# A change to a kernel

A Trainium2 kernel in raw Bass. Each change is traced through the code before it is run; then its result is given, and at the end why.

## The inputs

From the reference program:

~~~python
D_MODEL = 1024
BATCH = 1
SEQ = 512
DEPTH = 2
HEAD_DIM = 64
N_HEADS_A = 8
N_HEADS_B = 8
N_KV_HEADS_B = 2
DILATED_BRANCHES = ((128, 1), (512, 4), (2048, 16))
WINDOW_B = 128
REL_BUCKETS = 32
REL_MAX_DIST = 1024
N_REL_HEADS = N_HEADS_A + N_HEADS_B
D_ATTN_IN = (3 * N_HEADS_A + N_HEADS_B + 2 * N_KV_HEADS_B) * HEAD_DIM
D_ATTN_OUT = (N_HEADS_A + N_HEADS_B) * HEAD_DIM
RWKV_HEAD = 64
RWKV_HEADS = D_MODEL // RWKV_HEAD
DECAY_LORA = 64
AAA_LORA = 64
GATE_LORA = 128
D_FF = 4 * D_MODEL
N_ATTN_LAYERS = (DEPTH + 1) // 2
N_RWKV_LAYERS = DEPTH // 2
NORM_EPS = 1e-6
GN_EPS = 64e-5
NEG_INF = -1e30
F32 = jnp.float32
DEPTH_2 = 1
PLE_DIM = 256
S5_WIDTH = 512
S5_GROUP = 16
S5_GROUPS = S5_WIDTH // S5_GROUP
S5_STATE = 64
S5_DT_MIN = 1e-3
S5_DT_MAX = 1e-1
LRU_WIDTH = 1280
LRU_HEADS = 10
LRU_HEAD_DIM = LRU_WIDTH // LRU_HEADS
LRU_C = 8.0
CONV_WIDTH = 4
IN_COLS = 2 * S5_WIDTH + 2 * LRU_WIDTH + 2 * D_MODEL
_drawn_inputs = setup_inputs
def setup_inputs(seed=0):
    out = dict(first_inputs(seed))
    for name, value in second_inputs(seed + 1).items():
        if name != "x":
            out[name + "_2"] = value
    return out
def setup_inputs(seed=0):
    import zlib
    import numpy as np
    out = dict(_drawn_inputs(seed))
    spreads = {}
    factors = {'attn_sink': 8.0,
     'rk_gn_b': 4.613,
     'rk_w1': 5.709,
     'rk_w2': 6.013,
     's5_a_re_2': 64.0,
     's5_a_im_2': 37.576,
     's5_log_dt_2': 45.056,
     's5_b_re_2': 52.864,
     's5_b_im_2': 54.632,
     's5_c_re_2': 52.768,
     's5_c_im_2': 51.952,
     'conv_b_2': 5.697,
     'lru_b_a_2': 44.761,
     'lru_b_x_2': 8.0,
     'g_post_2': 2.849}
    for name, (base, spread) in spreads.items():
        noise = np.random.default_rng([zlib.crc32(name.encode()), seed]).standard_normal(out[name].shape)
        drawn = base * np.exp(spread * noise) if base else spread * noise
        out[name] = __import__('jax').numpy.asarray(drawn.astype(out[name].dtype))
    for name, factor in factors.items():
        out[name] = (out[name] * factor).astype(out[name].dtype)
    return out
~~~

## The kernel

This version passes the check below. Parts that the changes do not touch are left out, as marked.

~~~python
from contextlib import ExitStack
import numpy as np
import concourse.bass as bass
from concourse import mybir
P = 128
SEQ = 512
D = 1024
DT = D // P
FF = 4 * D
FT = FF // P
HEAD = 64
NORM_EPS = 1e-6
# ... lines 13 to 15 left out
UPB = 8
RING = 4
AHEAD = 2
BLOCK = UPB * P
CH = 64
# ... lines 21 to 24 left out
XT = S5W // P
LRUW = 1280
LT = LRUW // P
# ... lines 28 to 35 left out
SINK_W = 3 * P + SEQ
SINK_AT = 4
PAD = SEQ + 2
# ... lines 39 to 52 left out
SPLIT = {"qk", "v", "attn_out", "w_in", "up0a", "down0a", "up0b", "down0b", "up1a", "down1a", "up1b", "down1b"}
def plan():
    first_block, first_tile, last_tile, split_count = {}, {}, [], []
    tile = split = 0
    for name, n, k in DENSE:
        first_block[name], first_tile[name] = len(last_tile), tile
        units = n * k
        for b in range(-(-units // UPB)):
# ... lines 61 to 63 left out
            split_count.append(split)
        tile += n
    return first_block, first_tile, last_tile, split_count
FIRST_BLOCK, FIRST_TILE, LAST_TILE, SPLIT_COUNT = plan()
SHAPE = {name: (n, k) for name, n, k in DENSE}
NBLOCKS = len(LAST_TILE)
# ... lines 70 to 75 stand in the diff
    return XT - 1 + 3 * p
def s5_out_after(p):
    return XT + 4 + 3 * p
# ... lines 79 to 96 left out
def constants():
# ... lines 98 to 107 left out
    row, col = np.arange(CH)[:, None], np.arange(CH)[None, :]
    def both(m):
        return np.concatenate([m, m], axis=0)
    def level(rows_first, l):
        w = 1 << l
        same = (row // (2 * w)) == (col // (2 * w))
        low, high = (row, col) if rows_first else (col, row)
# ... lines 115 to 136 left out
def program(nc, t, out):
    ctx = ExitStack()
    with ctx:
        def sb(name, width):
            return ctx.enter_context(nc.sbuf_tensor(name, [P, width], F32))
        sems = {}
        def sem(name):
            if name not in sems:
                sems[name] = ctx.enter_context(nc.semaphore(name))
            return sems[name]
        def rounded(name, buf, width, first=0, dtype=F32R):
            return nc.alloc_sbuf_tensor_at(name, [P, width], dtype, offset=nc.lookup_mloc(buf).addr + 4 * first)
        ring = sb("ring", RING * BLOCK)
        ring_lo = rounded("ring_lo", ring, RING * BLOCK)
        ring_hi = ctx.enter_context(nc.sbuf_tensor("ring_hi", [P, RING * BLOCK], F32R))
# ... lines 152 to 157 left out
        rstd = sb("rstd", SEQ)
# ... lines 159 to 163 left out
        lines_dram = nc.dram_tensor("bias_lines", [16, 2 * SEQ], F32)
# ... lines 165 to 177 left out
        def bank(b, width=SEQ):
            return ps[:, b * SEQ:b * SEQ + width]
        def tile(buf, i):
            return buf[:, bass.ts(i, SEQ)]
        def u_tile(i, shift=0):
            return u[:, bass.ds(i * PAD + 1 + shift, SEQ)]
        def u_lo_tile(i):
            return u_lo[:, bass.ds(i * PAD + 1, SEQ)]
        def col(name, i=0):
            return cols[:, bass.ds(COLS[name] + i, 1)]
        def const(name, i=0, width=P):
            return consts[:, CONSTS[name] + i * width:CONSTS[name] + (i + 1) * width]
        def square_tile(n, x):
            return u_tile(x) if n % 2 else sq[:, x % 2 * SEQ:(x % 2 + 1) * SEQ]
# ... lines 192 to 200 left out
        def derived(at, n=1):
            return der[:, at:at + n]
        wbuf = take(DT * SEQ)
# ... lines 204 to 215 left out
        attn_u_hi = take_rounded("attn_u_hi", DT * SEQ)
# ... lines 217 to 222 left out
        mid, mid_lo, mid_hi = take_parts("mid", FT // 2 * SEQ)
        mlp_u_hi = take_rounded("mlp_u_hi", DT * SEQ)
        relu = [take(SEQ) for _ in range(2)]
# ... lines 226 to 228 left out
        rT = wbuf
        kk = take(DT * SEQ)
        kTr = take(DT * SEQ)
# ... lines 232 to 244 left out
        R = [{name: spare.pop(0) for name in SCORES} for _ in range(2)]
# ... lines 246 to 270 left out
        in_u_hi = rounded("in_u_hi", arena, DT * SEQ)
# ... lines 272 to 309 left out
        y_ready, y_taken = sem("y_ready"), sem("y_taken")
        landed = [sem(f"weights_landed_{s}") for s in range(RING)]
        block = ctx.enter_context(nc.Block())
        @block.sync
        def _(sp):
# ... lines 315 to 348 left out
            def load_bias(i, half):
                for e in range(2):
                    head = i * 2 + e if half == 0 else i + 8 + 4 * e
                    src = bass.AP(lines_dram, head * (2 * SEQ), [[1, P], [1, SINK_W]])
# ... lines 353 to 371 left out
            b0, t0 = FIRST_BLOCK["w_in"], FIRST_TILE["w_in"]
            stream(FIRST_BLOCK["o"], b0 + RING)
            sp.wait_ge(y_ready, t0)
            sp.wait_ge(sem("sq_used"), 9 * DT)
# ... lines 376 to 383 left out
            for n in range(RING, len(IN_TILES)):
# ... lines 385 to 387 left out
                sp.wait_ge(y_ready, LAST_TILE[b0 + n - RING])
                slot = (b0 + n) % RING
                sp.dma_start(ring[:, slot * BLOCK:(slot + 1) * BLOCK], t["wall"][b0 + n]).then_inc(landed[slot], 16)
            assert loads == ST
# ... lines 392 to 426 stand in the diff
                if steps == 1:
                    step(0)
                else:
# ... lines 430 to 444 stand in the diff
                mm = nc.tensor.matmul(bank(5 + half)[0:16, :], rel_sb, onehot[:, half * SEQ:(half + 1) * SEQ],
# ... lines 446 to 453 stand in the diff
                    i, half, qi, _ = unit(n)
                    if m >= 2:
                        pe.wait_ge(sem("s_biased"), n - 3)
                    rows, (first, end) = slice(e * HEAD, (e + 1) * HEAD), key_blocks(n)
                    keys = (i if half == 0 else 4) * SEQ
# ... lines 459 to 470 left out
            def values(m):
                i, half, qi, _ = unit(2 * m)
                first, end = key_blocks(2 * m)
# ... lines 474 to 476 left out
                    pe.wait_ge(sem("attn_split"), idx - 1)
                for x in range(first, end):
                    for e in range(2):
                        at = x * 640 + (i * P if half == 0 else 512) + e * HEAD
                        mm = nc.tensor.matmul(bank(6 + half)[e * HEAD:(e + 1) * HEAD, qi * P:(qi + 1) * P],
# ... lines 482 to 487 left out
            t0, b0 = FIRST_TILE["v"], FIRST_BLOCK["qk"]
            for j in range(5):
                pe.wait_ge(y_taken, t0 + j - 1)
                first = SHAPE["qk"][0] * DT + j * DT
                b = b0 + first // UPB
                pe.wait_ge(sem("weights_split"), SPLIT_COUNT[b])
                for tok in range(4):
                    for x in range(DT):
                        at = (b % RING) * BLOCK + x * P
                        y = bank((t0 + j) % 2)[:, tok * P:(tok + 1) * P]
                        high = attn_u_hi[:, x * SEQ + tok * P:x * SEQ + (tok + 1) * P]
                        low = u_lo[:, x * PAD + 1 + tok * P:x * PAD + 1 + (tok + 1) * P]
                        w_hi, w_lo = ring_hi[:, at:at + P], ring_lo[:, at:at + P]
                        nc.tensor.matmul(y, high, w_hi, start=x == 0, stop=False)
                        nc.tensor.matmul(y, high, w_lo, start=False, stop=False)
                        mm = nc.tensor.matmul(y, low, w_hi, start=False, stop=x == DT - 1)
                mm.then_inc(y_ready, 1)
            pe.wait_ge(y_taken, FIRST_TILE["attn_out"])
            scores(1)
            for m in range(UNITS // 2):
# ... lines 508 to 510 left out
                turn(2 * m + 1)
                if m >= 1:
# ... lines 513 to 530 stand in the diff
                    pe.wait_ge(sem("kk_clamped"), x - 1)
                nc.tensor.matmul(bank(6 + x % 2), const("head_sum"), sq[:, x % 2 * SEQ:(x % 2 + 1) * SEQ],
                                 start=True, stop=True).then_inc(sem("kk_summed"), 1)
            for m, name in enumerate(["lora_w", "lora_a", "lora_g", "r", "k", "rv"]):
# ... lines 535 to 543 left out
            def each(out, a, alone):
                pe.nop(nofuse=True)
                for c in range(NCH):
                    for e in range(2):
                        rows, at = slice(e * HEAD, (e + 1) * HEAD), slice(c * CH, (c + 1) * CH)
                        mm = nc.tensor.matmul(out[rows, at], a[:, at], alone[e][:, at], start=True, stop=True)
                return mm
            def each_turned(out, a):
                for at in range(0, SEQ, P):
                    mm = nc.tensor.transpose(out[:, at:at + P], a[:, at:at + P], const("ident"))
                return mm
            A, B, C, O = [[bank(4 * d + x) for d in range(2)] for x in range(4)]
# ... lines 556 to 581 left out
            def pair(parity, n, prev, nxt):
                F = feats[parity]
# ... lines 584 to 586 left out
                    each(A[d], F[d]["be"], R[d]["al_alone"]).then_inc(sem("scores_ready"), 1)
# ... lines 588 to 604 left out
                    each(A[d], F[d]["be"], R[d]["ro_alone"]).then_inc(sem("scores_ready"), 1)
# ... lines 606 to 611 left out
                    each_turned(B[d], F[d]["be"]).then_inc(sem("scores_ready"), 1)
# ... lines 613 to 633 left out
                        each(B[d], R[d]["TT"], R[d]["X_alone"]).then_inc(sem("dt_ready"), 1)
# ... lines 635 to 648 left out
                for j in range(NCH):
# ... lines 650 to 694 left out
                    for d in range(2):
# ... lines 696 to 700 left out
                        if j < NCH - 1:
                            for e in range(2):
                                rows = slice(e * HEAD, (e + 1) * HEAD)
                                mm = nc.tensor.matmul(C[d][rows, 0:CH], F[d]["be"][:, at], u_alone[d][e],
                                                      start=False, stop=True)
                            mm.then_inc(sem("s_ready_rw"), 1)
                        for e in range(2):
                            rows = slice(e * HEAD, (e + 1) * HEAD)
                            mm = nc.tensor.matmul(O[d][rows, at], u_alone[d][e], R[d]["Mb"][:, at],
# ... lines 710 to 718 left out
            first, last = (lambda per, c=0: c), (lambda per, c=0: (DT - 1) * per + c)
            for step in range(3):
                hidden_out(first, step)
            pe.wait_ge(sem("z_taken"), 6)
            over_pairs(pe, pair)
            out_means(last, feats[(DT - 1) % 2])
# ... lines 725 to 734 stand in the diff
                else:
                    pe.wait_ge(sem("s5_in_taken"), 4 * p)
                pe.wait_ge(y_taken, FIRST_TILE["w_in"] + p // 2 + 1)
                for x in range(2):
                    for j in (2 * p, 2 * p + 1):
                        m, rows = j // 4, slice(j % 4 * 32, j % 4 * 32 + 32)
                        mm = nc.tensor.matmul(bank(2 + 2 * (j % 2) + x), s5b[rows, (2 * m + x) * P:(2 * m + x + 1) * P],
                                              tile(s5x, m)[rows, :], start=True, stop=True)
                mm.then_inc(sem("s5_in"), 1)
            def s5_out(p):
# ... lines 745 to 748 left out
                for n in range(4):
                    for j in (2 * p, 2 * p + 1):
# ... lines 751 to 754 left out
                        mm = nc.tensor.matmul(bank(6 + m % 2)[rows, :], w, v, start=n == 0, stop=n == 3)
                mm.then_inc(sem("s5_out"), 1)
            def s5_slot(n):
                for p in range(S5_PAIRS):
                    if s5_out_after(p) == n:
                        s5_out(p)
# ... lines 761 to 767 stand in the diff
                if n % UPB == 0:
                    b = b0 + n // UPB
                    pe.wait_ge(landed[b % RING], 16 * (b // RING + 1))
                at = ((b0 + n // UPB) % RING) * BLOCK + n % UPB * P
                pe.wait_ge(sem("conv_ready"), n // 2 + 1)
                nc.tensor.matmul(bank((t0 + n) % 2), ring[:, at:at + P], conv[n // 2], start=True, stop=True
                                 ).then_inc(y_ready, 1)
            dense("glu", lambda x: tile(s5x, x),
                  rhs_ready=lambda j, x: pe.wait_ge(sem("gelu_ready"), x + 1) if j == 0 else None)
            dense("w_bs", lambda x: tile(s5g, x),
                  rhs_ready=lambda j, x: pe.wait_ge(sem("s5_gated"), x + 1) if j == 0 else None)
# ... lines 779 to 786 stand in the diff
                  rhs_ready=lambda j, x: pe.wait_ge(sem("h_ready"), 4 * DT + x + 1) if j == 0 else None)
        @block.scalar
        def _(act):
            def squares(n, x, src):
                if n % 2 == 0 and x >= 2:
                    act.wait_ge(sem("sq_used"), DT * n + x - 1)
                nc.scalar.activation(square_tile(n, x), src, ACT.Square).then_inc(sem("sq_ready"), 1)
            def split_high(b, i=0, step=0):
                slot = slice(b % RING * BLOCK, (b % RING + 1) * BLOCK)
                act.wait_ge(landed[b % RING], i * (16 * step // RING) + 16 * (b // RING + 1))
# ... lines 797 to 808 stand in the diff
                    if n == 0:
# ... lines 810 to 815 stand in the diff
                for x in range(DT):
                    if splits and x + AHEAD < DT:
                        split_high(FIRST_BLOCK[name] + x + AHEAD)
                    act.wait_ge(y_ready, FIRST_TILE[name] + x + 1)
                    squares(n, x, bank((FIRST_TILE[name] + x) % 2))
                    nc.scalar.activation(tile(dst, x), bank((FIRST_TILE[name] + x) % 2), ACT.Copy).then_inc(y_taken, 1)
# ... lines 822 to 831 left out
            nc.scalar.activation(tmp(0), derived(X_, ST), ACT.Tanh, scale=0.5).then_inc(sem("s5_exp"), 1)
            nc.scalar.activation(tmp(1), derived(TH_, ST), ACT.Sin).then_inc(sem("s5_exp"), 1)
            nc.scalar.activation(tmp(2), derived(TH_, ST), ACT.Sin, scale=0.5).then_inc(sem("s5_exp"), 1)
            act.wait_ge(sem("lam_abs"), 1)
            nc.scalar.activation(tmp(10)[:, 0:LT], tmp(9)[:, 0:LT], ACT.Exp, scale=-1.0).then_inc(sem("lam_exp"), 1)
# ... lines 837 to 847 stand in the diff
            for x in range(5):
                split_high(DT + x + AHEAD)
                take_tile("qk", DT + x, tile(kT, x))
            for x in range(5):
                split_high(DT + 5 + x + AHEAD)
                take_tile("v", x, vtok.rearrange("p (t n) -> p t n", t=4)[:, :, x * P:(x + 1) * P])
            def exponent(n):
                i, half, qi, e = unit(n)
# ... lines 856 to 887 left out
            def turn_table(j):
# ... lines 889 to 893 left out
                nc.scalar.activation(c, a, ACT.Sin, scale=TWO_PI / 2).then_inc(sem("table_step"), 1)
                nc.scalar.activation(sn, a, ACT.Sin, scale=TWO_PI).then_inc(sem("table_step"), 1)
                act.wait_ge(sem("table_step"), 4 * j + 1)
                nc.scalar.activation(c, c, ACT.Square).then_inc(sem("table_step"), 1)
                act.wait_ge(sem("table_step"), 4 * j + 3)
                nc.scalar.activation(c, c, ACT.Copy, scale=-2.0, bias=1.0).then_inc(sem("table_step"), 1)
# ... lines 900 to 919 stand in the diff
                            if half == 0 or b < b0 + 2 * DT:
                                split_high(b)
                        if half == 0:
                            act.wait_ge(y_ready, t0 + x + 1)
                            nc.scalar.activation(tile(wbuf, x), bank((t0 + x) % 2), ACT.Copy).then_inc(y_taken, 1)
# ... lines 925 to 932 left out
            pre_norm(4)
            act.wait_ge(sem("mu_ready"), 1)
            for m, c in enumerate([1, 4, 5, 0, 2, 3]):
                if m >= 2:
                    name = ["lora_w", "lora_a", "lora_g", "r"][m - 2]
# ... lines 938 to 944 stand in the diff
                if m == 0:
                    continue
# ... lines 947 to 956 left out
            for x in range(DT):
# ... lines 958 to 960 left out
                nc.scalar.activation(sq[:, x % 2 * SEQ:(x % 2 + 1) * SEQ], tile(kTr, x), ACT.Square,
                                     scale=col("k_k", x)).then_inc(sem("kk_squared"), 1)
# ... lines 963 to 1003 left out
                    nc.scalar.activation(F[d]["be"], F[d]["al"], ACT.Square).then_inc(sem("o_squared"), 1)
# ... lines 1005 to 1009 left out
            def pair(parity, n, prev, nxt):
                F, G = feats[parity], feats[1 - parity]
# ... lines 1012 to 1060 left out
            first, last = (lambda per, c=0: c), (lambda per, c=0: (DT - 1) * per + c)
            for step in range(3):
                features(first, feats[0], step)
            for d in range(2):
                decays(first, feats[0], d)
            for k in range(4):
                spread(first, feats[0], k)
            over_pairs(act, pair)
            out_squares(last, feats[(DT - 1) % 2])
# ... lines 1070 to 1082 stand in the diff
                if name == "s5x":
                    nc.scalar.activation(tile(s5x, x), src, ACT.Copy).then_inc(y_taken, 1)
                elif name == "lrux":
                    nc.scalar.activation(lrux[:, x * LPAD + CONV - 1:(x + 1) * LPAD], src, ACT.Copy).then_inc(y_taken, 1)
                elif name in ("gs", "gl"):
                    nc.scalar.activation(tile(gs if name == "gs" else gl, x), src, ACT.Sigmoid).then_inc(y_taken, 1)
# ... lines 1089 to 1146 left out
        def _(dve):
            V_ = nc.vector
            steps = [0]
            def mark(ins):
                steps[0] += 1
                ins.then_inc(sem("param_step"), 1)
# ... lines 1153 to 1173 stand in the diff
                at = slice(half * SEQ, (half + 1) * SEQ)
                V_.tensor_tensor(line_sb[:, at], bank(5 + half)[0:16, :], line_const[:, at], ALU.add
# ... lines 1176 to 1180 left out
            TT, TS, STT = V_.tensor_tensor, V_.tensor_scalar, V_.scalar_tensor_tensor
# ... lines 1182 to 1248 left out
            link(TT(mu0, cs("mu_prev", 6 * DT), cs("mu_next", 6 * DT), ALU.add))
            TS(mu0, mu0, -1.0, 1.0, ALU.mult, ALU.add).then_inc(sem("mu_ready"), 1)
# ... lines 1251 to 1258 stand in the diff
                dve.wait_ge(sem("s_ready"), n + 1)
                if qi == 0:
                    dve.wait_ge(sem(f"bias_landed_{2 * half + e}"), 16 * (i + 1))
# ... lines 1262 to 1276 left out
            def output_low(idx):
                at = idx // 2 + idx % 2 * 4
                dve.wait_ge(sem("attn_high"), idx + 1)
                TT(by_block(tile(attnT_lo, at)), head_output(idx), by_block(tile(attnT_hi, at).bitcast(F32)), ALU.subtract
                   ).then_inc(sem("attn_split"), 1)
            for n in range(UNITS):
                biased(n)
                if n >= 1:
                    weights(n - 1)
                if n % 8 == 5 and n >= 8:
# ... lines 1287 to 1293 stand in the diff
                    dve.wait_ge(sem("table_step"), 4 * (j - 2) + 2)
                iota = const("iota", 0, SEQ)
                link(TS(a, iota, der[:, PHH + j:PHH + j + 1], None, ALU.mult))
                link(TS(b, a, ROUND, -ROUND, ALU.add, ALU.add))
                link(TT(a, a, b, ALU.subtract))
                link(STT(out=a, in0=iota, scalar=der[:, PHL + j:PHL + j + 1], in1=a, op0=ALU.mult, op1=ALU.add))
# ... lines 1300 to 1316 stand in the diff
                t0 = FIRST_TILE[f"down{n}b"]
                for x in range(DT):
                    dve.wait_ge(y_ready, t0 + x + 1)
                    TT(tile(wbuf, x), tile(wbuf, x), bank((t0 + x) % 2), ALU.add).then_inc(y_taken, 1)
# ... lines 1321 to 1327 stand in the diff
                    dve.wait_ge(sem("mix_started"), m * DT + x + 1)
                    STT(out=tile(mixb[m % 2], x), in0=u_tile(x, -1), scalar=col("mu_prev", c * DT + x),
# ... lines 1330 to 1349 left out
            def features(n, F, ends_at, step):
                if step == 0:
                    for d in range(2):
                        r = F[d]
                        dve.wait_ge(sem("z_taken"), n(6, 1 + d))
                        src, dst = (r["al"], r["ro"]) if d == 0 else (r["al"][:, ::-1], r["ro"][:, ::-1])
# ... lines 1356 to 1404 left out
            def pair(parity, n, prev, nxt):
                F, G = feats[parity], feats[1 - parity]
# ... lines 1407 to 1474 left out
            first, last = (lambda per, c=0: c), (lambda per, c=0: (DT - 1) * per + c)
            for step in range(4):
                features(first, feats[0], p_end[0], step)
            over_pairs(dve, pair)
            out_centered(last, feats[(DT - 1) % 2])
# ... lines 1480 to 1489 stand in the diff
                    return lrux[:, x * LPAD + n:x * LPAD + n + SEQ]
                part = conv_sum[x % 2]
                dve.wait_ge(y_taken, t0 + XT + x + 1)
                link(TS(part, tap(0), col("conv_w", x), col("conv_b", x), ALU.mult, ALU.add))
# ... lines 1494 to 1575 left out
        def _(pool):
            G = nc.gpsimd
            up = u[:, :].rearrange("p (t n) -> p t n", t=DT)
            G.memset(up[:, :, 0:1], 0.0).then_inc(sem("pads_zeroed"), 1)
            G.memset(up[:, :, PAD - 1:PAD], 0.0).then_inc(sem("pads_zeroed"), 1)
            def split_low(b, i=0, step=0):
                slot = slice(b % RING * BLOCK, (b % RING + 1) * BLOCK)
                pool.wait_ge(sem("weights_high"), i * step + SPLIT_COUNT[b])
                G.tensor_tensor(ring_lo[:, slot], ring[:, slot], ring_hi[:, slot].bitcast(F32), ALU.subtract
                                ).then_inc(sem("weights_split"), 1)
            def split_stream(first, end):
                assert (end - first) % RING == 0
# ... lines 1588 to 1597 stand in the diff
            for i in range(4):
                if i:
                    pool.wait_ge(sem("p_ready"), 16 * i)
                for r in range(4):
                    head = i + 4 * (r % 2)
# ... lines 1603 to 1611 stand in the diff
                G.tensor_copy(v_st, pair_tile(vTr, n)).then_inc(sem("v_staged"), 1)
            for a in alone_a + alone_b + [v_alone]:
                for e in range(2):
                    G.memset(a[e], 0.0).then_inc(sem("alone_zeroed"), 1)
# ... lines 1616 to 1622 left out
                        G.tensor_tensor(r["be"], r["be"], pair_tile(kk, n), ALU.mult).then_inc(sem("rate_kk"), 1)
# ... lines 1624 to 1626 left out
                        G.tensor_tensor(r["be"], r["be"], r["ka"], ALU.mult).then_inc(sem("be_ready"), 1)
# ... lines 1628 to 1642 left out
                    G.tensor_tensor(chunks(R[d]["TT"]), chunks(R[d]["L"]), mask("level", d * LEVELS), ALU.mult
                                    ).then_inc(sem("tt_masked"), 1)
                for d in range(2):
                    pool.wait_ge(sem("tt_masked"), n(2, d + 1))
                    G.tensor_tensor(chunks(R[d]["TT"]), chunks(R[d]["TT"]), eye, ALU.add).then_inc(sem("tt_started"), 1)
# ... lines 1648 to 1657 left out
            first = lambda per, c=0: c
            stage_v(first)
# ... lines 1660 to 1668 stand in the diff
            for x in range(LT):
                pool.wait_ge(y_taken, FIRST_TILE["lru"] + 2 * x + 2)
                G.tensor_tensor(conv[x], conv[x], i_t[x % 2], ALU.mult).then_inc(sem("lru_in"), 1)
# ... lines 1672 to 1678 stand in the diff
def units(w):
    k, n = w.shape
# ... lines 1681 to 1685 left out
def lay_out(**inputs):
# ... lines 1687 to 1691 left out
    qk = np.concatenate([wi[:, 0:na], wi[:, 3 * na:4 * na][:, order], wi[:, na:2 * na], wi[:, 4 * na:4 * na + P]], axis=1)
# ... lines 1693 to 1698 left out
    w_in = units(a["w_in_2"][0])
# ... lines 1700 to 1705 left out
    half = FF // 2
    for n in range(2):
        for part, at in (("a", slice(0, half)), ("b", slice(half, FF))):
# ... lines 1709 to 1717 left out
        half = slice(64 * d, 64 * d + 64)
# ... lines 1719 to 1755 left out
~~~

## The check

Each version is built for the chip and then run in the instruction-level simulator with its race detector on. The run must end, and the outputs must be finite and agree with the reference within bounds. A version can fail by a data race, a semaphore race, a deadlock, NaN or inf, wrong values, a read of memory that it has not written, or a refusal by the build. The simulator fills memory that was never written with NaN and refuses most reads of bytes that still belong to an earlier tile.

## Change 1, to the kernel above

~~~diff
--- before.py
+++ after.py
@@ -70,6 +70,14 @@
 IN_TILES = ([("s5x", x) for x in range(XT)] + [("lrux", x) for x in range(LT)] + [("gs", x) for x in range(DT)]
             + [("gl", x) for x in range(DT)] + [("s5g", x) for x in range(XT)] + [("lrug", x) for x in range(LT)])
 IN_COLUMN = {"s5x": 0, "s5g": XT, "lrux": 2 * XT, "lrug": 2 * XT + LT, "gs": 2 * XT + 2 * LT, "gl": 2 * XT + 2 * LT + DT}
+FOLDED = (2, 6)
+LEAD = 2
+def y_bank(name, j):
+    if name in ("up0a", "up1a") and LEAD <= j < 2 * LEAD:
+        return j
+    return (FIRST_TILE[name] + j) % 2
+def normed_before(n):
+    return DT * (n - sum(f < n for f in FOLDED))
 GATED = 2 * DT + XT + LT
 S5_PAIRS = ST // 2
 def s5_in_after(p):
@@ -392,35 +400,52 @@
             stream(FIRST_BLOCK["lru"], NBLOCKS)
         @block.tensor
         def _(pe):
-            def dense(name, rhs, steps=1, rhs_ready=None, after=None):
+            def dense(name, rhs, steps=1, rhs_ready=None, after=None, lead=None):
                 n, k = SHAPE[name]
                 per = n // steps
                 b0, t0 = FIRST_BLOCK[name], FIRST_TILE[name]
+                def product(i, j, x):
+                    unit = j * k + x
+                    b = b0 + unit // UPB
+                    if unit % UPB == 0 or x == 0:
+                        if name in SPLIT:
+                            pe.wait_ge(sem("weights_split"), i * (per * k // UPB) + SPLIT_COUNT[b])
+                        else:
+                            rounds = per * k // UPB // RING if steps > 1 else 0
+                            pe.wait_ge(landed[b % RING], i * (16 * rounds) + 16 * (b // RING + 1))
+                    if rhs_ready is not None:
+                        rhs_ready(j, x)
+                    at = (b % RING) * BLOCK + unit % UPB * P
+                    y = bank(y_bank(name, j))
+                    if name in SPLIT:
+                        high, low = rhs(x)
+                        w_hi, w_lo = ring_hi[:, at:at + P], ring_lo[:, at:at + P]
+                        nc.tensor.matmul(y, w_hi, high, start=x == 0, stop=False)
+                        nc.tensor.matmul(y, w_lo, high, start=False, stop=False)
+                        return nc.tensor.matmul(y, w_hi, low, start=False, stop=x == k - 1)
+                    return nc.tensor.matmul(y, ring[:, at:at + P], rhs(x), start=x == 0, stop=x == k - 1)
+                def bank_free(i, j):
+                    if y_bank(name, j) >= 2:
+                        return
+                    before = 2 * LEAD if y_bank(name, 2) == 2 and LEAD <= j < 3 * LEAD else 2
+                    if t0 + j >= before:
+                        pe.wait_ge(y_taken, i * per + (t0 + j - before + 1))
                 def step(i):
-                    for j in range(per):
-                        if t0 + j >= 2:
-                            pe.wait_ge(y_taken, i * per + (t0 + j - 1))
+                    first = 0
+                    if lead is not None:
+                        first = LEAD
                         for x in range(k):
-                            unit = j * k + x
-                            b = b0 + unit // UPB
-                            if unit % UPB == 0 or x == 0:
-                                if name in SPLIT:
-                                    pe.wait_ge(sem("weights_split"), i * (per * k // UPB) + SPLIT_COUNT[b])
-                                else:
-                                    rounds = per * k // UPB // RING if steps > 1 else 0
-                                    pe.wait_ge(landed[b % RING], i * (16 * rounds) + 16 * (b // RING + 1))
-                            if rhs_ready is not None:
-                                rhs_ready(j, x)
-                            at = (b % RING) * BLOCK + unit % UPB * P
-                            if name in SPLIT:
-                                high, low = rhs(x)
-                                y, w_hi, w_lo = bank((t0 + j) % 2), ring_hi[:, at:at + P], ring_lo[:, at:at + P]
-                                nc.tensor.matmul(y, w_hi, high, start=x == 0, stop=False)
-                                nc.tensor.matmul(y, w_hi, low, start=False, stop=False)
-                                mm = nc.tensor.matmul(y, w_lo, high, start=False, stop=x == k - 1)
-                                continue
-                            mm = nc.tensor.matmul(bank((t0 + j) % 2), ring[:, at:at + P], rhs(x),
-                                                  start=x == 0, stop=x == k - 1)
+                            lead(x)
+                            for j in range(LEAD):
+                                if x == 0:
+                                    bank_free(i, j)
+                                mm = product(i, j, x)
+                                if x == k - 1:
+                                    mm.then_inc(y_ready, 1)
+                    for j in range(first, per):
+                        bank_free(i, j)
+                        for x in range(k):
+                            mm = product(i, j, x)
                         mm.then_inc(y_ready, 1)
                         if after is not None:
                             after(j)
@@ -430,15 +455,20 @@
                     assert per % 2 == 0 and per * k % (UPB * RING) == 0
                     with pe.Fori(0, steps) as i:
                         step(i)
-            def mean_square(n):
-                for x in range(DT):
-                    pe.wait_ge(sem("sq_ready"), DT * n + x + 1)
-                    if x == 0 and n:
-                        pe.wait_ge(sem("rms_ready"), n)
-                    nc.tensor.matmul(bank(7), const("mean"), square_tile(n, x),
-                                     start=x == 0, stop=x == DT - 1).then_inc(sem("sq_used"), 1)
-            def split_tile(n):
-                return lambda j, x: pe.wait_ge(sem("u_split"), DT * n + x + 1) if j == 0 else None
+            def mean_square(n, x):
+                pe.wait_ge(sem("sq_ready"), DT * n + x + 1)
+                if x == 0 and n:
+                    pe.wait_ge(sem("rms_ready"), n)
+                nc.tensor.matmul(bank(7), const("mean"), square_tile(n, x),
+                                 start=x == 0, stop=x == DT - 1).then_inc(sem("sq_used"), 1)
+            def tile_before(n):
+                return lambda j: mean_square(n, j - 1) if j else None
+            def split_tile(n, norm=None):
+                def ready(x):
+                    if norm is not None:
+                        mean_square(norm, x)
+                    pe.wait_ge(sem("u_split"), DT * n + x + 1)
+                return ready
             pe.wait_ge(sem("rel_loaded"), 16)
             pe.wait_ge(sem("onehot_loaded"), 16)
             for half in range(2):
@@ -446,8 +476,9 @@
                                       start=True, stop=True)
             mm.then_inc(sem("lines_ready"), 1)
             pe.wait_ge(sem("consts_loaded"), 16)
-            mean_square(0)
-            dense("qk", lambda x: (tile(attn_u_hi, x), u_lo_tile(x)), rhs_ready=split_tile(0))
+            for x in range(DT):
+                mean_square(0, x)
+            dense("qk", lambda x: (tile(attn_u_hi, x), u_lo_tile(x)), lead=split_tile(0))
             def scores(m):
                 for e in range(2):
                     n = 2 * m + e
@@ -513,18 +544,23 @@
                     values(m - 1)
             values(UNITS // 2 - 1)
             dense("attn_out", lambda x: (tile(attnT_hi, x), tile(attnT_lo, x)),
-                  rhs_ready=lambda j, x: pe.wait_ge(sem("attn_split"), 2 * (x % 4) + x // 4 + 1) if j == 0 else None)
-            mean_square(1)
+                  rhs_ready=lambda j, x: pe.wait_ge(sem("attn_split"), 2 * (x % 4) + x // 4 + 1) if j == 0 else None,
+                  after=tile_before(1))
+            mean_square(1, DT - 1)
             def mlp(n, first_norm):
-                mean_square(first_norm)
-                for half, part in enumerate("ab"):
-                    dense(f"up{n}{part}", lambda x: (tile(mlp_u_hi, x), u_lo_tile(x)), steps=2,
-                          rhs_ready=split_tile(n + 1))
-                    dense(f"down{n}{part}", lambda x: (tile(mid_hi, x), tile(mid_lo, x)), steps=4, rhs_ready=lambda j, x: (
-                        pe.wait_ge(sem("mid_split"), FT * n + FT // 2 * half + x + 1) if j == 0 else None))
-                mean_square(first_norm + 1)
+                def up(part, **kw):
+                    dense(f"up{n}{part}", lambda x: (tile(mlp_u_hi, x), u_lo_tile(x)), **kw)
+                def down(half, **kw):
+                    dense(f"down{n}{'ab'[half]}", lambda x: (tile(mid_hi, x), tile(mid_lo, x)), rhs_ready=lambda j, x: (
+                        pe.wait_ge(sem("mid_split"), FT * n + FT // 2 * half + x + 1) if j == 0 else None), **kw)
+                up("a", lead=split_tile(n + 1, first_norm))
+                down(0, steps=4)
+                up("b", steps=2)
+                down(1, after=tile_before(first_norm + 1))
+                mean_square(first_norm + 1, DT - 1)
             mlp(0, 2)
-            mean_square(4)
+            for x in range(DT):
+                mean_square(4, x)
             def head_norm(x):
                 pe.wait_ge(sem("kk_squared"), x + 1)
                 if x >= 2:
@@ -725,10 +761,11 @@
             out_bonus(last, feats[(DT - 1) % 2])
             out_variances(last, feats[(DT - 1) % 2])
             pe.wait_ge(sem("pair_done"), DT)
-            dense("o", lambda x: tile(rT, x))
-            mean_square(5)
+            dense("o", lambda x: tile(rT, x), after=tile_before(5))
+            mean_square(5, DT - 1)
             mlp(1, 6)
-            mean_square(8)
+            for x in range(DT):
+                mean_square(8, x)
             def s5_in(p):
                 if p == 0:
                     pe.wait_ge(sem("s5b_landed"), 16)
@@ -761,7 +798,7 @@
                 for p in range(S5_PAIRS):
                     if s5_in_after(p) == n:
                         s5_in(p)
-            dense("w_in", lambda x: (tile(in_u_hi, x), u_lo_tile(x)), rhs_ready=split_tile(3), after=s5_slot)
+            dense("w_in", lambda x: (tile(in_u_hi, x), u_lo_tile(x)), lead=split_tile(3), after=s5_slot)
             t0, b0 = FIRST_TILE["lru"], FIRST_BLOCK["lru"]
             for n in range(2 * LT):
                 pe.wait_ge(y_taken, t0 + n - 1)
@@ -779,8 +816,8 @@
             dense("w_bl", lambda x: tile(lrug, x),
                   rhs_ready=lambda j, x: pe.wait_ge(sem("lru_gated"), x + 1) if j == 0 else None)
             dense("w_out", lambda x: tile(gs, x),
-                  rhs_ready=lambda j, x: pe.wait_ge(sem("merged"), x + 1) if j == 0 else None)
-            mean_square(9)
+                  rhs_ready=lambda j, x: pe.wait_ge(sem("merged"), x + 1) if j == 0 else None, after=tile_before(9))
+            mean_square(9, DT - 1)
             pe.wait_ge(sem("p_loaded"), 16)
             dense("ple", lambda x: pT[:, x * SEQ:(x + 1) * SEQ])
             dense("gate", lambda x: tile(h, x),
@@ -797,12 +834,12 @@
                 nc.scalar.activation(ring_hi[:, slot], ring[:, slot], ACT.Copy).then_inc(sem("weights_high"), 1)
             def split_u_high(n, u_hi):
                 for x in range(DT):
-                    act.wait_ge(sem("normed"), n * DT + x + 1)
+                    act.wait_ge(sem("normed"), normed_before(n) + x + 1)
                     nc.scalar.activation(tile(u_hi, x), u_tile(x), ACT.Copy).then_inc(sem("u_high"), 1)
             def root_mean(n):
                 act.wait_ge(sem("sq_used"), DT * (n + 1))
                 if n:
-                    act.wait_ge(sem("normed"), DT * n)
+                    act.wait_ge(sem("rstd_ready"), n)
                 nc.scalar.activation(rstd[:, :], bank(7), ACT.Sqrt, bias=const("eps", 0, 1)).then_inc(sem("rms_ready"), 1)
             def pre_norm(n):
                 for x in range(DT):
@@ -810,6 +847,9 @@
                         act.wait_ge(sem("x_loaded"), 16)
                     else:
                         act.wait_ge(sem("h_ready"), (n // 2 - 1) * DT + x + 1)
+                    if n in FOLDED:
+                        g = col("norm_g", n * DT + x)
+                        nc.scalar.activation(tile(mlp_u_hi, x), tile(h, x), ACT.Copy, scale=g).then_inc(sem("u_high"), 1)
                     squares(n, x, tile(h, x))
                 root_mean(n)
             def take_out(name, n, dst=wbuf, splits=False):
@@ -837,11 +877,12 @@
             act.wait_ge(sem("lines_summed"), 2)
             act.dma_start(lines_dram[:, :], line_sb).then_inc(sem("lines_stored"), 16)
             pre_norm(0)
-            for b in range(AHEAD):
+            for b in range(AHEAD + 1):
                 split_high(b)
             split_u_high(0, attn_u_hi)
             for x in range(DT):
-                split_high(x + AHEAD)
+                if x:
+                    split_high(x + AHEAD)
                 act.wait_ge(y_ready, FIRST_TILE["qk"] + x + 1)
                 nc.scalar.activation(by_block(tile(qT, x))[:, :, ::-1], by_block(bank((FIRST_TILE["qk"] + x) % 2)), ACT.Copy,
                                      scale=float(HEAD) ** -0.5).then_inc(y_taken, 1)
@@ -900,20 +941,25 @@
                 act.wait_ge(sem("table_step"), 4 * j + 4)
                 act.dma_start(tables_dram[j], cs).then_inc(sem(f"table_stored_{j % 2}"), 16)
             def mlp(n, first_norm):
-                for b in range(AHEAD):
+                for b in range(AHEAD + 1):
                     split_high(FIRST_BLOCK[f"up{n}a"] + b)
                 pre_norm(first_norm)
-                split_u_high(first_norm, mlp_u_hi)
+                def mid_high(j, i=0):
+                    act.wait_ge(sem("mid_ready"), i * 8 + (n * FT + j + 1))
+                    at = bass.ds(i * (8 * SEQ) + j % (FT // 2) * SEQ, SEQ)
+                    nc.scalar.activation(mid_hi[:, at], mid[:, at], ACT.Copy).then_inc(sem("mid_high"), 1)
                 for half, part in enumerate("ab"):
-                    t0, b0 = FIRST_TILE[f"up{n}{part}"], FIRST_BLOCK[f"up{n}{part}"]
-                    with act.Fori(0, 2) as i:
-                        for j in range(8):
-                            split_high(b0 + j + AHEAD, i, 8)
-                            act.wait_ge(y_ready, i * 8 + (t0 + j + 1))
-                            nc.scalar.activation(relu[j % 2], bank((t0 + j) % 2), ACT.Relu).then_inc(sem("relu_ready"), 1)
-                            act.wait_ge(y_taken, i * 8 + (t0 + j + 1))
-                            at = bass.ds(i * (8 * SEQ) + j * SEQ, SEQ)
-                            nc.scalar.activation(mid_hi[:, at], mid[:, at], ACT.Copy).then_inc(sem("mid_high"), 1)
+                    b0 = FIRST_BLOCK[f"up{n}{part}"]
+                    if half == 0:
+                        for j in range(FT // 2):
+                            if j:
+                                split_high(b0 + j + AHEAD)
+                            mid_high(j)
+                    else:
+                        with act.Fori(0, 2) as i:
+                            for j in range(8):
+                                split_high(b0 + j + AHEAD, i, 8)
+                                mid_high(FT // 2 + j, i)
                     t0, b0 = FIRST_TILE[f"down{n}{part}"], FIRST_BLOCK[f"down{n}{part}"]
                     for x in range(DT):
                         for b in range(b0 + 2 * x + AHEAD, b0 + 2 * x + 2 + AHEAD):
@@ -938,7 +984,7 @@
                     act.wait_ge(y_ready, FIRST_TILE[name] + SHAPE[name][0])
                 for x in range(DT):
                     if m == 0:
-                        act.wait_ge(sem("normed"), 4 * DT + x + 1)
+                        act.wait_ge(sem("normed"), normed_before(4) + x + 1)
                     at = MU0 + c * DT + x
                     nc.scalar.activation(tile(mixb[m % 2], x), u_tile(x), ACT.Copy, scale=der[:, at:at + 1]
                                          ).then_inc(sem("mix_started"), 1)
@@ -1070,13 +1116,13 @@
             out_deviations(last, feats[(DT - 1) % 2])
             take_out("o", 5, kTr)
             mlp(1, 6)
-            for b in range(AHEAD):
+            for b in range(AHEAD + 1):
                 split_high(FIRST_BLOCK["w_in"] + b)
             pre_norm(8)
             split_u_high(8, in_u_hi)
             t0 = FIRST_TILE["w_in"]
             for n, (name, x) in enumerate(IN_TILES):
-                if n + AHEAD < len(IN_TILES):
+                if 0 < n < len(IN_TILES) - AHEAD:
                     split_high(FIRST_BLOCK["w_in"] + n + AHEAD)
                 act.wait_ge(y_ready, t0 + n + 1)
                 src = bank((t0 + n) % 2)
@@ -1153,21 +1199,37 @@
             def link(ins):
                 mark(ins)
                 dve.wait_ge(sem("param_step"), steps[0])
-            def normalise(n, g, x_of, out_of):
+            def inverse_root(n):
                 dve.wait_ge(sem("rms_ready"), n + 1)
-                V_.reciprocal(rstd[:, :], rstd[:, :]).then_inc(sem("rstd_ready"), 1)
+                V_.reciprocal(rstd[:, :] if n in FOLDED else bank(6), rstd[:, :]).then_inc(sem("rstd_ready"), 1)
                 dve.wait_ge(sem("rstd_ready"), n + 1)
-                for x in range(DT):
-                    V_.scalar_tensor_tensor(out=out_of(x), in0=x_of(x), scalar=col(g[0], g[1] + x), in1=rstd[:, :],
-                                            op0=ALU.mult, op1=ALU.mult).then_inc(sem("normed"), 1)
-            def pre_norm(n, g):
-                normalise(n, g, lambda x: tile(h, x), u_tile)
-            def split_u_low(n, u_hi):
-                for x in range(DT):
-                    dve.wait_ge(sem("u_high"), n * DT + x + 1)
-                    TT(u_lo_tile(x), u_tile(x), tile(u_hi, x).bitcast(F32), ALU.subtract).then_inc(sem("u_split"), 1)
-            def post_norm(n, g, buf=wbuf):
-                normalise(n, g, lambda x: tile(buf, x), lambda x: tile(buf, x))
+            def scaled(g, x, src, dst):
+                V_.scalar_tensor_tensor(out=dst, in0=src, scalar=col(g[0], g[1] + x), in1=bank(6),
+                                        op0=ALU.mult, op1=ALU.mult).then_inc(sem("normed"), 1)
+            def pre_norm(n, g, split=None, u_hi=None):
+                inverse_root(n)
+                for x in range(DT + 2):
+                    if x < DT:
+                        scaled(g, x, tile(h, x), u_tile(x))
+                    if split is not None and x >= 2:
+                        dve.wait_ge(sem("u_high"), split * DT + x - 1)
+                        V_.tensor_tensor(u_lo_tile(x - 2), u_tile(x - 2), tile(u_hi, x - 2).bitcast(F32), ALU.subtract
+                                         ).then_inc(sem("u_split"), 1)
+            def post_norm(n, g, buf=wbuf, split=None):
+                inverse_root(n)
+                for x in range(DT + 2):
+                    if x < DT:
+                        scaled(g, x, tile(buf, x), tile(buf, x))
+                    if 1 <= x <= DT:
+                        dve.wait_ge(sem("normed"), normed_before(n) + x)
+                        V_.tensor_tensor(tile(h, x - 1), tile(h, x - 1), tile(buf, x - 1), ALU.add
+                                         ).then_inc(sem("h_ready"), 1)
+                    if split is not None and x >= 2:
+                        dve.wait_ge(sem("u_high"), split * DT + x - 1)
+                        V_.scalar_tensor_tensor(out=u_lo_tile(x - 2), in0=tile(h, x - 2),
+                                                scalar=col("norm_g", (n + 1) * DT + x - 2),
+                                                in1=tile(mlp_u_hi, x - 2).bitcast(F32), op0=ALU.mult, op1=ALU.subtract
+                                                ).then_inc(sem("u_split"), 1)
             dve.wait_ge(sem("line_const_loaded"), 16)
             dve.wait_ge(sem("lines_ready"), 1)
             for half in range(2):
@@ -1251,8 +1313,7 @@
             link(TS(der[:, OMKA:OMKA + DT], cs("k_a", DT), -1.0, 1.0, ALU.mult, ALU.add))
             link(TS(small[:, 24:32], cols[:, COLS["sink"] + 8:COLS["sink"] + 16], -1.0, None, ALU.mult))
             V_.tensor_copy(small[:, 40:41], der[:, OMKA:OMKA + 1]).then_inc(sem("s5c_ready"), 1)
-            pre_norm(0, ("norm_g", 0))
-            split_u_low(0, attn_u_hi)
+            pre_norm(0, ("norm_g", 0), 0, attn_u_hi)
             def biased(n):
                 i, half, qi, e = unit(n)
                 r, w = n % 4, key_width(n)
@@ -1287,7 +1348,7 @@
                     output_low(n // 8 - 1)
             weights(UNITS - 1)
             output_low(7)
-            post_norm(1, ("norm_g", DT))
+            post_norm(1, ("norm_g", DT), split=1)
             def phase(j):
                 a, b = turn_a[j % 2], turn_b[j % 2]
                 if j >= 2:
@@ -1300,17 +1361,26 @@
                 link(TS(b, a, ROUND, -ROUND, ALU.add, ALU.add))
                 TT(a, a, b, ALU.subtract).then_inc(sem("s5_phase"), 1)
             def mlp(n, first_norm, g):
-                pre_norm(first_norm, ("norm_g", g * DT))
-                split_u_low(n + 1, mlp_u_hi)
+                inverse_root(first_norm)
+                def middle(part, j, i=0):
+                    t0, done = FIRST_TILE[f"up{n}{part}"], n * FT + "ab".index(part) * FT // 2
+                    at = bass.ds(i * (8 * SEQ) + j * SEQ, SEQ)
+                    dve.wait_ge(y_ready, i * 8 + (t0 + j + 1))
+                    TT(relu[j % 2], bank(y_bank(f"up{n}{part}", j)), rstd[:, :], ALU.mult).then_inc(y_taken, 1)
+                    dve.wait_ge(y_taken, i * 8 + (t0 + j + 1))
+                    STT(out=mid[:, at], in0=relu[j % 2], scalar=0.0, in1=relu[j % 2], op0=ALU.max, op1=ALU.mult
+                        ).then_inc(sem("mid_ready"), 1)
+                    dve.wait_ge(sem("mid_high"), i * 8 + (done + j + 1))
+                    TT(mid_lo[:, at], mid[:, at], mid_hi[:, at].bitcast(F32), ALU.subtract).then_inc(sem("mid_split"), 1)
                 for half, part in enumerate("ab"):
-                    t0, done = FIRST_TILE[f"up{n}{part}"], n * FT + half * FT // 2
-                    with dve.Fori(0, 2) as i:
-                        for j in range(8):
-                            at = bass.ds(i * (8 * SEQ) + j * SEQ, SEQ)
-                            dve.wait_ge(sem("relu_ready"), i * 8 + (done + j + 1))
-                            TT(mid[:, at], bank((t0 + j) % 2), relu[j % 2], ALU.mult).then_inc(y_taken, 1)
-                            dve.wait_ge(sem("mid_high"), i * 8 + (done + j + 1))
-                            TT(mid_lo[:, at], mid[:, at], mid_hi[:, at].bitcast(F32), ALU.subtract).then_inc(sem("mid_split"), 1)
+                    if half == 0:
+                        for j in range(FT // 2):
+                            middle(part, j)
+                    else:
+                        dve.wait_ge(y_taken, FIRST_TILE[f"up{n}b"])
+                        with dve.Fori(0, 2) as i:
+                            for j in range(8):
+                                middle(part, j, i)
                     if n == 1 and half == 0:
                         for j in range(ST):
                             phase(j)
@@ -1321,7 +1391,7 @@
                 post_norm(first_norm + 1, ("norm_g", (g + 1) * DT))
             mlp(0, 2, 2)
             pre_norm(4, ("norm_g", 4 * DT))
-            dve.wait_ge(sem("normed"), 5 * DT)
+            dve.wait_ge(sem("normed"), normed_before(5))
             dve.wait_ge(sem("pads_zeroed"), 2)
             for m, c in enumerate([1, 4, 5, 0, 2, 3]):
                 for x in range(DT):
@@ -1480,10 +1550,9 @@
             out_bonus(last, feats[(DT - 1) % 2])
             out_inverses(last, feats[(DT - 1) % 2])
             out_scaled(last, feats[(DT - 1) % 2])
-            post_norm(5, ("norm_g", 5 * DT), kTr)
+            post_norm(5, ("norm_g", 5 * DT), kTr, split=2)
             mlp(1, 6, 6)
-            pre_norm(8, ("g_pre", 0))
-            split_u_low(3, in_u_hi)
+            pre_norm(8, ("g_pre", 0), 3, in_u_hi)
             t0 = FIRST_TILE["w_in"]
             def convolve(x):
                 def tap(n):
@@ -1588,10 +1657,6 @@
                 with pool.Fori(0, (end - first) // RING) as i:
                     for j in range(RING):
                         split_low(first + j, i, RING)
-            def add_out(n, buf=wbuf):
-                for x in range(DT):
-                    pool.wait_ge(sem("normed"), n * DT + x + 1)
-                    G.tensor_tensor(tile(h, x), tile(h, x), tile(buf, x), ALU.add).then_inc(sem("h_ready"), 1)
             for b in range(FIRST_BLOCK["attn_out"] + AHEAD):
                 split_low(b)
             pool.wait_ge(sem("s5c_ready"), 1)
@@ -1603,9 +1668,7 @@
                     G.tensor_copy(s_sb[r][:, SINK_AT - 1:SINK_AT], small[:, 24 + head:25 + head]).then_inc(sem("sink_placed"), 1)
             for b in range(FIRST_BLOCK["attn_out"] + AHEAD, FIRST_BLOCK["up0a"]):
                 split_low(b)
-            add_out(1)
             split_stream(FIRST_BLOCK["up0a"], FIRST_BLOCK["lora_w"])
-            add_out(3)
             pool.wait_ge(y_taken, FIRST_TILE["o"])
             pool.wait_ge(sem("kk_ready"), DT)
             def stage_v(n):
@@ -1660,9 +1723,7 @@
             for step in range(2):
                 features(first, feats[0], step)
             over_pairs(pool, pair)
-            add_out(5, kTr)
             split_stream(FIRST_BLOCK["up1a"], FIRST_BLOCK["w_in"])
-            add_out(7)
             pool.wait_ge(y_ready, FIRST_TILE["w_in"])
             G.memset(lrux.rearrange("p (t n) -> p t n", t=LT)[:, :, 0:CONV - 1], 0.0).then_inc(sem("conv_zeroed"), 1)
             split_stream(FIRST_BLOCK["w_in"], FIRST_BLOCK["lru"])
@@ -1672,7 +1733,6 @@
             for x in range(DT):
                 pool.wait_ge(y_taken, FIRST_TILE["w_bl"] + x + 1)
                 G.tensor_tensor(tile(gs, x), tile(gs, x), tile(gl, x), ALU.add).then_inc(sem("merged"), 1)
-            add_out(9)
             for x in range(DT):
                 pool.wait_ge(sem("gated"), x + 1)
                 G.tensor_tensor(tile(gl, x), tile(gl, x), tile(h, x), ALU.add).then_inc(sem("final"), 1)
~~~

### Trace

1. Hunks in order.
 - FOLDED, LEAD, `y_bank` and `normed_before` are new. Tiles 2 and 3 of up0a and up1a move to banks 2 and 3.
 - `dense` gains `lead`: tiles 0 and 1 are built together, x by x. The low product order is swapped.
 - `mean_square` takes one x and is spread through `lead` or `after`; bank 7, sq_used.
 - PE `mlp`: up a and down b are unrolled. Norms 1, 5 and 9 go into attn_out, o and w_out.
 - ACT: normed counts, `root_mean` waits on rstd_ready, a folded copy writes mlp_u_hi, three blocks are split early, and mid_ready replaces relu_ready.
 - DVE: 1/rms goes to bank 6 (to rstd when folded). `post_norm` adds into h and makes u_lo. `middle` applies rstd.
 - Pool: every `add_out` goes.

2. normed counts. Norms 2 and 6 no longer increment it. `normed_before`: 1→8, 3→16, 4→24, 5→32, 7→40, 8→48. Real increments before norm 5 come from 0, 1, 3 and 4, which is 32, equal to `dve.wait_ge(sem("normed"), normed_before(5))`. In post_norm(1), x=1 waits for 9, the first scaled tile; x=8 waits for 16. The counts match.

3. u_high and u_split. Groups are norms 0, 2, 6 and 8, with split numbers 0, 1, 2 and 3. DVE at x handles tile x-2 and waits for split*8+x-1: x=2 gives one past the base, x=9 gives eight. PE waits for `DT * n + x + 1` with n=0,1,2,3. These agree.

4. Folded values. ACT writes hi = round(h*g) with g at `n * DT + x`, n=2 or 6. DVE uses `(n + 1) * DT + x - 2` with n=1 or 5, the same columns. The product lacks 1/rms per token. `TT(relu, bank, rstd, mult)` supplies it, and `op0=ALU.max, op1=ALU.mult` gives max(r,0)*r, the squared relu. Each instruction has one PSUM input at most, and fp32 writes to bank 6 are legal for DVE (the Trainium skill, PSUM page).

5. Can the lead deadlock in up0a? ACT at x copies hi, then squares into sq, waiting from x=2 for sq_used 16+x-1, which is mean_square(2, x-2). PE at x runs mean_square(2,x), then waits for u_split of x. DVE splits tile x in iteration x+2, needing ACT's hi copy x, which precedes square x. ACT x=2 copies hi, then needs PE x=0, which needs only square 0. ACT x=7 needs PE x=5, and PE x=5 sits behind u_split of tile 4, a DVE step needing ACT copy 4. No cycle. `root_mean(2)` waits for 24, reached at PE x=7.

6. Weights. In the lead, x=0 needs blocks b0 and b0+1. ACT splits b0 to b0+2 before `pre_norm`, skips j=0, then splits b0+3 at j=1. At j=15 it splits b0+17, down's second block, and down continues at its b0+2. Nothing is doubled or lost. Block b0+4 reuses slot b0 and its load needs y_ready of tile 0, already given. For w_in, `0 < n < len(IN_TILES) - AHEAD` starts at block 3. For qk, x=1 likewise splits block 3.

7. Banks in up0a (t0 = 13+5+8 = 26). Tiles 0 and 1 wait for y_taken 25 and 26. Tiles 2 and 3 use banks 2 and 3, with no wait. Were these freed? The last users are attention scores, whose DVE reads precede the attn_split waits PE passed in attn_out. For up1a, `pe.wait_ge(sem("pair_done"), DT)` stands before o. Tile 4 waits 26+4-4+1 = 27, tile 0 taken; tile 5 waits 28; tile 6 waits 31, tile 4 taken. Tile 15 waits 40, tile 13 taken. up b has `before` = 2 throughout, because its `y_bank(name, 2)` is 0 or 1.

8. Could y_taken be met by mixed increments? DVE's first in up0a follows y_ready 27, and PE had already waited for 26. Down a is counted by ACT after all sixteen mid_split. For up b, DVE first runs `dve.wait_ge(y_taken, FIRST_TILE[f"up{n}b"])`, putting it behind ACT's. Inside the loop only DVE counts. The writers stay ordered.

9. Bank 6 as the norm's factor.
 - Norm 0: DVE itself read the line sums there; `values` comes after the u_split waits.
 - Norm 1: head outputs were consumed before attn_split.
 - Norm 4: the head sums follow k tiles, built from mixes behind the normed wait of 32.
 - Norm 5: C[1] is bank 6, behind pair_done and o.
 - Norm 8: the first s5_out comes after tile 8, beyond all u_split(3).
 - Norm 9: the s5 outputs feed glu, far earlier in the chain.
 No foreign access overlaps.

10. Bank 7 is now opened inside dense calls. mean_square(1,0) follows attn_out tile 1, whose tile 0 waited for all eight attn_split, so half 1's head output is read. For o, pair_done covers O[1]. `pe.wait_ge(sem("rms_ready"), n)` guards reuse between norms.

11. rstd. `root_mean(n)` waits for rstd_ready n. Unfolded norms no longer read rstd after the reciprocal. Folded norm 2 is read by all `middle` calls; root_mean(3) needs sq_used 32, hence down0b's tiles, which follow every mid_split. The overwrite is late enough.

12. Down b with `after`: PE after tile 1 waits for the square of tile 0. The ACT lines making those squares are left out. If they stand inside the x loop, ACT's splits before square j-1 reach tile j's blocks, whose slots need tile j-2 only, and it runs. If they stood after the loop, the split for tile 4 would need tile 2 and hang. The printed lines do not decide. The loop's printed half-0 branch copies per x, so a per-x square fits it.

13. s5 slots: `after` is skipped for tiles 0 and 1 of w_in. s5_in_after(0) = 3 and s5_out_after(0) = 8, so no slot is lost.

14. h: post_norm waits normed before the add, and the split reads h after u_high, itself behind h_ready. ACT's early mlp_u_hi write comes after h_ready, when attention and pair operands are consumed. kTr is the third group of DT tiles in its arena; mlp_u_hi comes after wbuf and the mid parts, so it starts beyond kTr.

15. `middle` in the loop: relu[j%2] is rewritten only after mid_high of the earlier tile. mid_ready waits reach n*32+16+i*8+j+1, matching 32 increments per mlp. mid of up b overwrites down a's operands after ACT took all down a tiles. Removed relu_ready has no printed user left.

16. Weighing: no printed line gives a fault. The riskiest new access is the unguarded write of banks 2 and 3, closed for up1a by `pe.wait_ge(sem("pair_done"), DT)` and for up0a by the attn_split waits. The residual risk is the unseen square placement in down b. The forecast is a pass.

Verdict before the run: it passes the check (chance of passing: 84 in 100).

### Result

The version passed the check. It also gave the right result on a Trainium2 chip.

## Why change 1 passed

A near version failed with a semaphore race:

~~~text
SemaphoreRace: DVE (I-15760) increments semaphore 101:y_taken from 50 to 51 and is not ordered after PE (I-3333)'s wait for it >= 50, which can be met by Activation (I-12402) (incremented it to 50) and also by this update: on hardware the wait may pass after either.
~~~

From that version to this one:

~~~diff
--- before.py
+++ after.py
@@ -1378,4 +1378,5 @@
                             middle(part, j)
                     else:
+                        dve.wait_ge(y_taken, FIRST_TILE[f"up{n}b"])
                         with dve.Fori(0, 2) as i:
                             for j in range(8):
~~~

In mlp(0), `up0b` starts at tile 50 (26+16+8), so the tile before it, the last of `down0a`, is taken by Activation, which brings `y_taken` to 50. PE's tile 1 of `up0b` waits in `bank_free` for 51-2+1 = 50, meaning that this last tile has left bank 1.

PE's tile 0 needs only 49. When it is done, `y_ready` reaches 51 and DVE may run `middle("b", 0)`, which also increments `y_taken`. Without the added line, nothing orders DVE's increment behind Activation's. DVE could then supply the count of 50 and PE could overwrite bank 1 before Activation has copied it. The message shows both increments and PE's wait for 50; the tile names are recounted from the code.

`dve.wait_ge(y_taken, FIRST_TILE[f"up{n}b"])` holds DVE until Activation's increment has arrived. In the kernel before the change, DVE waited for `relu_ready`. Activation gave that after its own `down` takes, which ordered the two. DVE already read the bank and counted `y_taken` there. The change removed Activation's `Relu` read of the bank and with it the `relu_ready` link. `up0a` needs no such line: with `lead`, PE has waited for 25 and 26 before `y_ready` can reach 27. The rule behind the message: an increment that a `>=` wait did not count, but that could also meet it, must be ordered after the wait or after the increments that the wait counted.

The trace in hindsight. Step 8 decided it: it named the mixed increments, the added wait and why `up0a` escapes, though it did not compute the 50. Step 12 left the place of the squares in down b open; the pass rules out a placement that hangs. Step 14's arena order for `kTr`, step 7's score banks and the readers behind `pair_done` in steps 7, 9 and 10 rest on left-out lines. Step 9 lists norms 0, 1, 4, 5, 8 and 9 but not 3 and 7, which also write bank 6; no printed foreign access to bank 6 falls there.

To carry over. When a change removes a semaphore link between two engines that both count on one other semaphore, find at each handover what orders the next engine's first increment behind the previous engine's last, or behind each pending wait that either could meet.
